# A change to a kernel

A Trainium2 kernel in raw Bass. Each change is traced through the code before it is run; then its result is given, and at the end why.

## The inputs

From the reference program:

~~~python
D_MODEL = 2048
BATCH = 1
SEQ = 256
DEPTH = 1
DEC_BATCH = 8
DEC_SEQ = 4
PAST_LEN = 1024
PAGE_SIZE = 128
A_HEADS = 8
A_DQK = 128
A_DV = 256
A_QK_W = A_HEADS * A_DQK
A_V_W = A_HEADS * A_DV
A_CHUNK = 64
GATE_CAP = 15.0
B_HEADS = 16
B_Q_LORA = 512
B_KV_LORA = 512
B_NOPE = 128
B_ROPE = 64
B_QK = B_NOPE + B_ROPE
B_V = 128
ROPE_THETA = 10000.0
Q_BLOCK = 128
ATTN_SCALE = B_QK ** -0.5
D_FF = 5632
CONV_W = 3
EPS = 1e-6
IN_SPLITS = (A_QK_W, A_QK_W, A_V_W, A_V_W, A_HEADS, A_HEADS, B_Q_LORA, B_KV_LORA, B_ROPE, D_MODEL, D_MODEL)
D_IN = sum(IN_SPLITS)
kernel_name = 'hybrid_mlstm_mla_convffn_step'
~~~

The reference program's inputs, by name, type and shape:

~~~text
x_prompt: float32 [1, 256, 2048]
x_sample: float32 [8, 4, 2048]
cache_kv_latent: float32 [1, 80, 128, 512]
cache_k_rope: float32 [1, 80, 128, 64]
state_mlstm_C: float32 [1, 8, 8, 128, 256]
state_mlstm_n: float32 [1, 8, 8, 128]
state_mlstm_m: float32 [1, 8, 8]
state_conv: float32 [1, 8, 2, 11264]
page_table: int32 [8, 8]
g_attn_norm: float32 [1, 2048]
w_in: float32 [1, 2048, 11344]
b_gates: float32 [1, 16]
g_q_a: float32 [1, 512]
w_uq: float32 [1, 512, 16, 192]
g_qk_nope_q: float32 [1, 128]
g_qk_rope_q: float32 [1, 32]
g_kv_a: float32 [1, 512]
w_uk: float32 [1, 512, 16, 128]
w_uv: float32 [1, 512, 16, 128]
g_qk_nope_k: float32 [1, 128]
g_qk_rope_k: float32 [1, 32]
g_mlstm_out: float32 [1, 2048]
w_branch_a: float32 [1, 2048, 2048]
w_branch_b: float32 [1, 2048, 2048]
w_out: float32 [1, 2048, 2048]
g_ffn_norm: float32 [1, 2048]
w_up: float32 [1, 2048, 11264]
w_conv: float32 [1, 3, 11264]
b_conv: float32 [1, 11264]
w_down: float32 [1, 5632, 2048]
~~~

## The kernel

This version passes the check below. Parts that the changes do not touch are left out, as marked.

~~~python
from contextlib import ExitStack
import math
import numpy as np
import concourse.bass as bass
from concourse import mybir
F32 = mybir.dt.float32
F32R = mybir.dt.float32r
I32 = mybir.dt.int32
ALU = mybir.AluOpType
ACT = mybir.ActivationFunctionType
AX = mybir.AxisListType
P = 128
D = 2048
KC = D // P
S_P, NB, S_S = 256, 8, 4
N_S = NB * S_S
# ... lines 17 to 19 left out
NPG = PAST // PAGE
NPOOL = 80
AH, DQK, DV = 8, 128, 256
BH, QL, KVL, NOPE, ROPE, BV = 16, 512, 512, 128, 64, 128
LC = KVL // P
# ... lines 25 to 47 left out
    def div(self, n, add=0, mul=1):
# ... lines 49 to 53 left out
def need(eng, sem, value):
    if isinstance(value, int) and value < 1:
        return
    eng.wait_ge(sem, value)
class Own:
    def __init__(self, sem):
        self.sem, self.count = sem, At(0)
# ... lines 61 to 70 left out
def constants():
    parts, at, n = [], {}, 0
# ... lines 73 to 78 left out
        at[name] = (n, a.shape[0], a.shape[1])
# ... lines 80 to 92 left out
    same = q // S_S == s // S_S
# ... lines 94 to 107 left out
    half = ROPE // 2
# ... lines 109 to 116 left out
    parts, at, n = [], {}, 0
# ... lines 118 to 124 left out
def build(nc, A, O):
# ... lines 126 to 131 left out
    def sem(name):
        phase_sems.append(nc.alloc_semaphore(name=name))
        return phase_sems[-1]
# ... lines 135 to 147 left out
    with ctx:
        bank = [ctx.enter_context(nc.psum_tensor(f"bank{i}", [P, 512], F32)) for i in range(8)]
# ... lines 150 to 159 left out
        def arena(name, shape, at, dt=F32):
# ... lines 161 to 175 left out
        ones = C("ones")
# ... lines 177 to 181 left out
        def store(eng, dst, src, add=1):
# ... lines 183 to 215 left out
        def block(pe, n, z, xH, xL, width=P, kc=KC, first=True, last=True, ready=None):
# ... lines 217 to 227 left out
            for k in range(kc):
                lo = ws["lo"][:, n.mod(2), k * P:k * P + width]
                mm = pe.matmul(out, lo, xH(k), start=False, stop=last and k == kc - 1)
# ... lines 231 to 235 left out
        c_new = sb(kept, "c_new", [N_S, KVL])
# ... lines 237 to 252 left out
        nm = {x: lasting("nm_" + x) for x in ("sq", "sum", "rt", "r", "y", "hi", "lo")}
        nm_calls = [0]
        def norm_parts(ph, tag):
            return dict(sq=sb(ph, "sq" + tag, [P, 2, T]), r=sb(ph, "r" + tag, [P, T]), y=sb(ph, "y" + tag, [P, 2, T]))
        class Norm:
# ... lines 258 to 263 left out
            def add(self, pe, c):
                pe.wait_ge(nm["sq"], self.c0 + c + 1)
                pe.matmul(self.ps[:, 0:T], ones, self.buf["sq"][:, c % 2, :], start=c == 0,
                          stop=c == self.n - 1).then_inc(nm["sum"], 1)
            def tensor(self, pe):
                for c in range(self.n):
                    self.add(pe, c)
            def scalar(self, act, ready=lambda c: None):
                for c in range(self.n):
# ... lines 273 to 275 left out
                    act.activation(self.buf["sq"][:, c % 2, :], self.src[:, c, :], ACT.Square).then_inc(nm["sq"], 1)
                act.wait_ge(nm["sum"], self.c0 + self.n)
                need(act, nm["y"], self.c0)
                act.activation(self.buf["r"][:], self.ps[:, 0:T], ACT.Sqrt, scale=1.0 / (self.n * P), bias=eps).then_inc(nm["rt"], 1)
# ... lines 280 to 283 left out
            def vector(self, dve):
                dve.wait_ge(nm["rt"], self.k0 + 1)
# ... lines 286 to 315 left out
        HB = BH // 2
        W0 = ROPE + 2 * AH
        h2 = ROPE // 2
        with ExitStack() as heads:
# ... lines 320 to 324 left out
            c_tok = sb(heads, "c_tok", [P, 3, KVL])
# ... lines 326 to 330 left out
            u_reg = arena("u_reg", [P, 2, 2, KVL], 2 * XB + WB)
# ... lines 332 to 336 left out
            rw = sb(heads, "rw", [P, 3 * P])
            rb = sb(heads, "rb", [P, T])
            ssx = sb(heads, "ssx", [P, 3])
            rc = sb(heads, "rc", [P, T])
            gq = sb(heads, "gq", [P, 2])
            krg = sb(heads, "krg", [P, 3, W0])
            rot = sb(heads, "rot", [P, 4, 3, h2])
# ... lines 344 to 346 left out
            t2_, s_sb = rb, rc[:, 0:S_P]
            x_tok = x_reg[:].rearrange("p (t d) -> p t d", t=3)
            qT = x_reg[:, 0:BH * T].rearrange("p (h t) -> p h t", h=BH)
            sqq = x_reg[:, BH * T:BH * T + 4 * T].rearrange("p (s t) -> p s t", s=4)
            xT = xT_reg[:].rearrange("p (k t) -> p k t", k=KC)
            qr = xT_reg[:, 0:HB * T].rearrange("p (h t) -> p h t", h=HB)
            sqk = xT_reg[:, HB * T:HB * T + 4 * T].rearrange("p (s t) -> p s t", s=4)
            sqr = xT_reg[:, (HB + 4) * T:(HB + 6) * T].rearrange("p (s t) -> p s t", s=2)
            smp = xT_reg[:, (HB + 6) * T:(HB + 6) * T + BH * N_S].rearrange("p (h s) -> p h s", h=BH)
            cqH, cqL = (qlat[:].rearrange("p k b o h s -> p (k b o h s)")[:, i * LC * T:(i + 1) * LC * T].rearrange("p (k t) -> p k t", k=LC) for i in range(2))
            sqc = c_tok[:].rearrange("p t c -> p (t c)")[:, 0:LC * T].rearrange("p (k t) -> p k t", k=LC)
# ... lines 358 to 364 stand in the diff
            ho = u_reg[:, 0].rearrange("p s c -> p (s c)").rearrange("p (s a c) -> p s a c", s=2, a=2)
            def B2(name):
                o, r, n = where2[name]
                return cp[0:r, o:o + n]
            cosT, sinT, perm, onecol = (B2(x) for x in ("cosT", "sinT", "perm", "onecol"))
            cos, sin = (C(x).rearrange("p (t d) -> p t d", t=3) for x in ("cos", "sin"))
# ... lines 371 to 374 left out
            gates_in, id_in, cp_in, rows_zero, rows_in, vec_t, vec_in = (sem(x) for x in ("gates_in", "id_in", "cp_in", "rows_zero", "rows_in", "vec_t", "vec_in"))
            x_in = [sem(f"x_in{t}") for t in range(3)]
            x_t, x_cp, x_one, x_ss, x_rt, x_rc, x_rw, x_rb, x_re, x_y, x_H, x_L = (
                sem("x_" + x) for x in ("t", "cp", "one", "ss", "rt", "rc", "rw", "rb", "re", "y", "H", "L"))
            xT_out, xH_out, xL_out = sem("xT_out"), sem("xH_out"), sem("xL_out")
            c_land = [sem(f"c_land{s}") for s in range(4)]
            c_done = sem("c_done")
# ... lines 382 to 391 stand in the diff
                sem("k_" + x) for x in ("mm", "sq", "smp", "sum", "add", "rt", "rc", "new", "nadd", "nrt"))
            u_t, u_ev, u_q, u_ab, u_abt, u_h, u_l = (sem("uk_" + x) for x in ("t", "ev", "q", "ab", "abt", "h", "l"))
            v_mm, v_ev = sem("vv_mm"), sem("vv_ev")
            e_s, e_sc, e_sm, e_mx, e_ex, e_rc, e_nm, e_t, e_tev, e_o, e_oev = (
                sem("e_" + x) for x in ("s", "sc", "sm", "mx", "ex", "rc", "nm", "t", "tev", "o", "oev"))
            def slot_of(i):
                return (N0 + i) % 4
            def landed(eng, i):
                eng.wait_ge(c_land[slot_of(i)], 16 * (i // 4 + 1))
# ... lines 401 to 406 stand in the diff
                @blk.sync
                def _(sp):
                    sp.dma_start(cst[:, 0:NID], table_dram[:, 0:NID]).then_inc(id_in, 16)
                    sp.dma_start(x_tok[0:N_S, 2, :], A["x_sample"].rearrange("b s d -> (b s) d")).then_inc(x_in[2], 16)
                    for t in range(2):
                        sp.dma_start(x_tok[:, t, :], A["x_prompt"][0, t * P:(t + 1) * P]).then_inc(x_in[t], 16)
# ... lines 413 to 419 left out
                    def small(n):
# ... lines 421 to 425 left out
                        sp.dma_start(slot[:, :, 0:ROPE], w_in_v[:, :, O_KR:O_KR + ROPE]).then_inc(w_landed[0], 16)
                        sp.dma_start(slot[:, :, ROPE:W0], w_in_v[:, :, O_I:O_I + 2 * AH]).then_inc(gates_in, 16)
# ... lines 428 to 480 left out
                    for p in range(PAIRS):
# ... lines 482 to 487 left out
                def _(pe):
# ... lines 489 to 501 left out
                    for t, (t0, n) in enumerate(TILES):
                        mm = pe.matmul(bank[7][:, t0:t0 + n], rw[0:n, t * P:(t + 1) * P], ident[0:n, 0:n], start=True, stop=True)
                    mm.then_inc(x_rb, 1)
                    for c in range(3, KC):
                        turn_x(c)
                    def half(n, k):
# ... lines 508 to 511 left out
                    for k in range(KC):
                        pe.wait_ge(x_L, k + 1)
                        for n in range(2):
                            if k == 0:
                                pe.wait_ge(w_hi, n + 1)
                            half(n, k)
                    for n in range(2):
                        pe.wait_ge(w_lo, n + 1)
                        for k in range(KC):
                            mm = pe.matmul(bank[n][:, 0:T], ws["lo"][:, n, k * P:(k + 1) * P], xnH[:, k, :], start=False, stop=k == KC - 1)
                        mm.then_inc(w_done, 1)
                    def latent_sums(i, b):
                        for c in range(LC):
                            pe.wait_ge(z_free[c], i + 1)
                            mm = pe.matmul(b[:, 0:T], ones, sqc[:, c, :], start=c == 0, stop=c == LC - 1)
                        mm.then_inc(a_sum, 1)
# ... lines 528 to 533 left out
                    def queries(p):
# ... lines 535 to 537 left out
                        def product(out, w, wl):
                            for k in range(LC):
                                pe.matmul(out, w(k), cqH[:, k, :], start=k == 0, stop=False)
                                pe.matmul(out, w(k), cqL[:, k, :], start=False, stop=False)
                                mm = pe.matmul(out, wl(k), cqH[:, k, :], start=False, stop=k == LC - 1)
                            return mm
                        for a in range(2):
# ... lines 545 to 547 left out
                            else:
                                pe.wait_ge(q_sq, h - 3)
                            cols = slice(a * NOPE, (a + 1) * NOPE)
                            product(bank[(h + 1) % 4][:, 0:T], lambda k: w_[:, k, cols], lambda k: wl[:, k, cols]).then_inc(q_mm, 1)
                        if p == 1:
                            pe.wait_ge(a_rt, 2)
                        need(pe, q_rsq, p - 1)
                        product(bank[4 + p % 2][:, 0:T], lambda k: w_[:, k, 2 * NOPE:], lambda k: wl[:, k, 2 * NOPE:]).then_inc(c_done, 1)
                    def turned(p):
                        pe.wait_ge(q_ra, p + 1)
                        if p == 0:
                            pe.wait_ge(kg_ev, 2)
                        need(pe, q_t2, p)
                        pe.matmul(bank[6][:, 0:T], perm, ra(p), start=True, stop=True).then_inc(q_pm, 1)
                    def squares(p):
# ... lines 563 to 576 stand in the diff
                    pe.wait_ge(x_cp, KC)
                    pe.wait_ge(cst_in, 16)
                    pe.wait_ge(cp_in, 16)
                    pe.wait_ge(cq_lo, 1)
                    for p in range(PAIRS):
                        queries(p)
# ... lines 583 to 591 left out
                    def keys(h):
                        landed(pe, KCH + h // 4)
                        if h < 2:
                            pe.wait_ge(q_sq, (13, 16)[h])
# ... lines 596 to 598 left out
                        for k in range(LC):
                            mm = pe.matmul(bank[1 - h % 2][:, 0:T], w_[:, k, h % 4 * P:(h % 4 + 1) * P], ckvT[:, k, :], start=k == 0, stop=k == LC - 1)
                        mm.then_inc(k_mm, 1)
                    def flip(h):
                        if h < 2:
                            pe.wait_ge(q_sq, 14 + h)
# ... lines 605 to 610 left out
                    def absorb(j):
                        pe.wait_ge(u_ev, 4 * j + 4)
                        need(pe, u_ab, j)
                        if j == 0:
                            pe.wait_ge(s_rt, 2)
                            pe.wait_ge(m_q, 1)
                        for g in range(4):
                            mm = pe.matmul(bank[6][g * N_S:(g + 1) * N_S, :], smp[:, 4 * j + g, :], ukT[g], start=True, stop=True)
                        mm.then_inc(u_q, 1)
# ... lines 620 to 625 left out
                    def key_sums(i):
# ... lines 627 to 629 left out
                        mm = pe.matmul(b[:].rearrange("p (a s) -> p a s", a=2), ones, sqk[:, 2 * i % 4:2 * i % 4 + 2, 0:S_P], start=True, stop=True)
                        mm.then_inc(k_sum, 1)
# ... lines 632 to 638 left out
                    for h in range(BH + 3):
                        if h < BH:
                            keys(h)
                        if h == 0:
                            turned(PAIRS - 1)
                            squares(PAIRS - 1)
                        if h == 1:
                            pe.wait_ge(kg_d, 1)
# ... lines 647 to 659 stand in the diff
                            flip(h - 2)
                        if h == 2:
                            pe.wait_ge(s_ev, 1)
                            pe.wait_ge(q_t2, PAIRS)
                            for t in range(2):
                                tr = pe.transpose(bank[6][:, t * P:(t + 1) * P], s_sb[:, t * P:(t + 1) * P], ident)
                            tr.then_inc(s_t, 1)
                            pe.wait_ge(m_rt, 1)
                            pe.wait_ge(q_rot, PAIRS)
                            pe.matmul(bank[5][0:ROPE, 0:HB * N_S], ident[:, ROPE:], qr[:, :, S_P:], start=True, stop=True).then_inc(m_sh, 1)
                            latent_rows(0)
                        if h == 3:
                            pe.wait_ge(r_sq, 1)
                            pe.wait_ge(m_qr, 2)
                            pe.matmul(bank[5][:, 0:S_P], ones[0:ROPE, :], sqkr[0:ROPE, 0:S_P], start=True, stop=True).then_inc(r_sum, 1)
# ... lines 675 to 684 left out
                    def new_keys():
                        pe.wait_ge(k_smp, BH)
                        need(pe, k_add, PAIRS - 1)
                        b = bank[4][0:N_S, 0:BH]
                        pe.matmul(b, sqkr[0:ROPE, S_P:T], ones[0:ROPE, 0:BH], start=True, stop=False)
                        for h in range(BH):
                            mm = pe.matmul(b[:, h:h + 1], sqkS[:, h, :], ones[:, 0:1], start=False, stop=h == BH - 1)
                        mm.then_inc(k_new, 1)
                    def values_of(g, t):
                        landed(pe, VCH + g)
                        u = 2 * g + t
                        if u < 2:
                            pe.wait_ge(k_sq, BH - u)
                        else:
                            pe.wait_ge(v_ev, u - 1)
                        w_ = chunk_of(VCH + g, 512)
                        for k in range(LC):
                            mm = pe.matmul(bank[t][:], ckvT[:, k, t * P:(t + 1) * P], w_[:, k, :], start=k == 0, stop=k == LC - 1)
                        mm.then_inc(v_mm, 1)
                    def scores(p):
                        for a in range(2):
# ... lines 706 to 708 left out
                            elif h < 4:
                                pe.wait_ge(k_add, PAIRS)
# ... lines 711 to 713 left out
                        for t, (c0, c1) in enumerate(((0, P), (P, 3 * P))):
# ... lines 715 to 717 left out
                            for a in range(2):
                                h = 2 * p + a
                                at = slice(a * ROPE, (a + 1) * ROPE)
                                mm = pe.matmul(bank[2 + h % 4][:, c0:c1], qr[at, p, t * P:(t + 1) * P], kr2[at, 0:c1 - c0], start=False, stop=True)
                                if t == 1:
                                    mm.then_inc(e_s, 1)
# ... lines 724 to 731 left out
                    def values(h):
# ... lines 733 to 736 left out
                        need(pe, e_oev, h)
                        cols = slice(h * BV, (h + 1) * BV)
                        pe.matmul(bank[7][:, 0:S_P], vv[:, 0, cols], pT[:, h % 2, 0:S_P], start=True, stop=False)
                        pe.matmul(bank[7][:, P:S_P], vv[:, 1, cols], pT[:, h % 2, S_P:], start=False, stop=True).then_inc(e_o, 1)
                    def step(p):
                        turn_p(2 * p)
# ... lines 743 to 752 stand in the diff
                    absorbed(3)
                    new_keys()
                    scores(0)
                    values_of(1, 0)
                    values_of(1, 1)
                    scores(1)
                    for p in range(PAIRS):
# ... lines 760 to 762 left out
                def _(act):
# ... lines 764 to 800 left out
                    def root(i, b):
                        act.wait_ge(a_sum, i + 1)
                        need(act, a_n, LC * i)
                        act.activation(rc[:], b[:, 0:T], ACT.Sqrt, scale=1.0 / QL, bias=eps).then_inc(a_rt, 1)
# ... lines 805 to 828 left out
                    uq_high(1)
                    act.wait_ge(q_g, 2)
                    act.wait_ge(xT_out, 16)
                    def queries(p):
                        for a in range(2):
                            h = 2 * p + a
# ... lines 835 to 841 stand in the diff
                        need(act, q_c, p - 1)
                        act.activation(y[:, p % 2, :], bank[4 + p % 2][:, 0:T], ACT.Copy, scale=gq[:, 1:2]).then_inc(q_ra, 1)
                        act.activation(sqr[:, p % 2, :], bank[4 + p % 2][:, 0:T], ACT.Square).then_inc(q_rsq, 1)
                    for p in range(PAIRS):
                        queries(p)
                        if p + 2 < PAIRS:
                            uq_high(p + 2)
                        if p == 0:
# ... lines 850 to 856 left out
                            act.activation(gate_tok[:], krg[:, :, ROPE:], ACT.Copy)
# ... lines 858 to 868 left out
                    def high_part(j):
                        act.wait_ge(u_abt, j + 1)
                        for k in range(LC):
                            q_ = bank[7][:, k * P:(k + 1) * P].rearrange("p (g b s) -> p b g s", g=4, b=NB)
                            act.activation(qlat[:, k, :, 0, 4 * j:4 * j + 4, :], q_, ACT.Copy).then_inc(u_h, 1)
# ... lines 874 to 881 left out
                    for h in range(BH):
                        keys(h)
                        if h == 0:
                            act.wait_ge(q_ind, PAIRS)
                            act.activation(s_sb, bank[7][:, 0:S_P], ACT.Copy).then_inc(s_ev, 1)
                        if h == 1:
                            act.wait_ge(m_sum, 1)
                            act.activation(smr[:], bank[5][:].rearrange("p (h s) -> p h s", h=BH), ACT.Sqrt, scale=1.0 / BQK, bias=eps).then_inc(m_rt, 1)
# ... lines 890 to 892 left out
                        if h == 2:
                            act.wait_ge(s_t, 1)
                            q_ = bank[6][:, 0:2 * P].rearrange("p (t g j) -> p t g j", t=2, g=4)[:, :, :, 0:4]
                            for t in range(2):
                                act.activation(rq[:, t, :].rearrange("p (j g) -> p g j", g=4), q_[:, t], ACT.Sqrt, scale=1.0 / BQK, bias=eps).then_inc(s_rt, 1)
# ... lines 898 to 910 left out
                    for i in range(PAIRS - 2, PAIRS):
# ... lines 912 to 915 left out
                    def values_of(g, t):
                        act.wait_ge(v_mm, 2 * g + t + 1)
                        act.activation(vv[:, t, g * 512:(g + 1) * 512], bank[t][:], ACT.Copy).then_inc(v_ev, 1)
# ... lines 919 to 935 left out
                    values_of(0, 0)
                    high_part(3)
                    values_of(0, 1)
# ... lines 939 to 942 left out
                    values_of(1, 0)
                    values_of(1, 1)
                    for p in range(PAIRS):
                        turned_p(2 * p)
                        if p:
                            out(2 * p - 1)
                        turned_p(2 * p + 1)
                        if p + 1 < PAIRS:
                            exps(2 * p + 2)
# ... lines 952 to 970 stand in the diff
                        pool.tensor_copy(sqkS[:, h, :], sqk[:, h % 4, S_P:]).then_inc(k_smp, 1)
                @blk.vector
                def _(dve):
                    dve.memset(rows[:], 0.0).then_inc(rows_zero, 1)
                    dve.memset(ssx[:], 1.0).then_inc(x_one, 1)
                    dve.memset(krg[:], 0.0).then_inc(kg_z, 1)
# ... lines 977 to 981 left out
                    dve.tensor_copy(rw[:].rearrange("p (t m) -> p t m", t=3), ssx[:].unsqueeze(2).broadcast_to([P, 3, P])).then_inc(x_rw, 1)
# ... lines 983 to 985 left out
                    dve.scalar_tensor_tensor(gq[:, 0:1], vec[:, G_NQ:G_NQ + 1], SCALE, vec[:, G_NK:G_NK + 1], ALU.mult, ALU.mult).then_inc(q_g, 1)
                    dve.scalar_tensor_tensor(gq[:, 1:2], vec[:, G_RQ:G_RQ + 1], SCALE, vec[:, G_RK:G_RK + 1], ALU.mult, ALU.mult).then_inc(q_g, 1)
# ... lines 988 to 1001 left out
                    def latent(i, dst, gain):
                        dve.wait_ge(a_rt, i + 1)
                        dve.reciprocal(rc[:], rc[:]).then_inc(a_rc, 1)
                        dve.wait_ge(a_rc, i + 1)
                        for c in range(LC):
                            dve.scalar_tensor_tensor(dst[:, c, :], dst[:, c, :], vec[:, gain + c:gain + c + 1], rc[:], ALU.mult, ALU.mult).then_inc(a_n, 1)
# ... lines 1008 to 1027 left out
                    def rotated(p):
                        dve.wait_ge(q_ra, p + 1)
                        dve.tensor_tensor(qr[:, p, :], y[:, p % 2, :], cosT, ALU.mult).then_inc(q_c, 1)
                        dve.wait_ge(q_pm, p + 1)
                        need(dve, q_rot, p)
                        dve.tensor_tensor(t2_[:], bank[6][:, 0:T], sinT, ALU.mult).then_inc(q_t2, 1)
                        dve.wait_ge(q_t2, p + 1)
                        dve.wait_ge(q_c, p + 1)
                        dve.tensor_tensor(qr[:, p, :], qr[:, p, :], t2_[:], ALU.add).then_inc(q_rot, 1)
                    def key_rope():
                        dve.wait_ge(kg_ev, 2)
                        k1, k2 = krg[:, :, 0:h2], krg[:, :, h2:ROPE]
                        for j, (x, w) in enumerate(((k1, cos), (k2, sin), (k2, cos), (k1, sin))):
                            dve.tensor_tensor(rot[:, j], x, w, ALU.mult).then_inc(kg_m, 1)
                        dve.wait_ge(kg_m, 4)
                        dve.tensor_tensor(krr[:, :, 0:h2], rot[:, 0], rot[:, 1], ALU.subtract).then_inc(kg_r, 1)
                        dve.tensor_tensor(krr[:, :, h2:], rot[:, 2], rot[:, 3], ALU.add).then_inc(kg_r, 1)
# ... lines 1045 to 1054 left out
                    for p in range(PAIRS):
                        rotated(p)
                        if p + 3 < PAIRS:
# ... lines 1058 to 1061 left out
                    dve.wait_ge(m_rt, 1)
                    dve.reciprocal(smr[:], smr[:]).then_inc(m_rc, 1)
                    dve.wait_ge(m_rc, 1)
                    dve.tensor_tensor(smp, qT[:, :, S_P:], smr[:], ALU.mult).then_inc(m_q, 1)
                    sr_ = smr[0:ROPE].rearrange("p (x a) s -> p x a s", a=2)
                    qs_ = qrS[:].rearrange("p (x a) s -> p x a s", a=2)
                    dve.tensor_tensor(qs_[:, :, 0, :], qr[0:ROPE, :, S_P:], sr_[:, :, 0, :], ALU.mult).then_inc(m_qr, 1)
                    dve.wait_ge(m_sh, 1)
                    dve.tensor_tensor(qs_[:, :, 1, :], bank[5][0:ROPE, 0:HB * N_S].rearrange("p (x s) -> p x s", x=HB), sr_[:, :, 1, :], ALU.mult).then_inc(m_qr, 1)
# ... lines 1071 to 1078 left out
                    def key_norm(i):
                        dve.wait_ge(k_sum, i + 1)
                        dve.tensor_tensor(rkb[:, 2 * i:2 * i + 2, :], bank[4 + i % 2][:].rearrange("p (a s) -> p a s", a=2),
                                          ssrb[:].unsqueeze(1).broadcast_to([P, 2, S_P]), ALU.add).then_inc(k_add, 1)
# ... lines 1083 to 1086 left out
                    def low_part(j):
                        for k in range(LC):
                            q_ = bank[7][:, k * P:(k + 1) * P].rearrange("p (g b s) -> p b g s", g=4, b=NB)
# ... lines 1090 to 1118 left out
                    def soft(h):
                        s_ = sm[:, h % 4, :]
# ... lines 1121 to 1153 left out
        with ExitStack() as ph:
            NJ = NPG + 1
            HQ = BH * S_S
            HALF = NPG // 2
            GC = 512
# ... lines 1159 to 1177 left out
            sq = sb(ph, "sq_n", [P, 2, GC])
            qrC = krr2[0:ROPE, 0:2, 1, :]
            rT = sb(ph, "rT", [ROPE, 2, P])
            sqr = sb(ph, "sqr_n", [P, 2, ROPE])
            scn = sb(ph, "scn", [N_S, NB, BH, S_S])
            gap = sb(ph, "gap", [P, (ARENA - nc.sbuf_base) % 4096 // 4])
            latf = sb(ph, "latf", [P, 2, NPG, KVL + ROPE])
# ... lines 1185 to 1188 left out
            sc = sb(ph, "sc_s", [P, 2, NJ, HQ])
# ... lines 1190 to 1245 left out
            with nc.Block() as blk:
                @blk.sync
                def _(sp):
# ... lines 1249 to 1279 left out
                    sp.wait_ge(f_o, NJ * (NB - 1))
# ... lines 1281 to 1293 left out
                def _(pe):
                    def turn(b, j):
# ... lines 1296 to 1299 left out
                        for k in range(LC):
                            pe.transpose(bank[4][:, k * P:(k + 1) * P], latf[:, b.mod(2), j, k * P:(k + 1) * P], ident)
                        pe.transpose(bank[7][0:ROPE, 0:P], latf[:, b.mod(2), j, KVL:], ident).then_inc(f_t, 1)
                    def keys(b, j):
# ... lines 1304 to 1308 left out
                        for g in range(KG):
# ... lines 1310 to 1315 left out
                            cols = slice(c0, c1)
                            out = key_bank(g)[:, 0:c1 - c0]
                            if g == 0:
                                pe.matmul(out[:, parts(s)[0]], rT[:, a, :], qrC[:, s, :], start=True, stop=False, skip_group_check=True)
                            for k in range(LC):
                                h, lo = latH[:, a, k * P:(k + 1) * P], latL[:, a, k * P:(k + 1) * P]
                                pe.matmul(out, h, ukH[:, k, cols], start=g > 0 and k == 0, stop=False, skip_group_check=g == 0)
                                pe.matmul(out, h, ukL[:, k, cols], start=False, stop=False, skip_group_check=g == 0)
                                mm = pe.matmul(out, lo, ukH[:, k, cols], start=False, stop=k == LC - 1, skip_group_check=g == 0)
                            mm.then_inc(n_k, 1)
# ... lines 1326 to 1338 left out
                    def spread(b):
                        pe.wait_ge(f_mw, b.of(1, 1))
                        pe.matmul(bank[6][:, P:P + HQ], mxw[:, b.mod(2), :], ident[0:HQ, 0:HQ], start=True, stop=True).then_inc(f_mb, 1)
                    def denominators(b):
                        pe.wait_ge(f_ps, b.of(1, 1))
                        pe.matmul(bank[6][0:HQ, 0:1], psums[:, b.mod(2), :], ones[:, 0:1], start=True, stop=True)
                        pe.matmul(bank[6][HQ:, 0:1], psums[:, b.mod(2), :], ones[:, 0:1], start=True, stop=True).then_inc(f_sum, 1)
                    def last_denominators(b):
                        pe.wait_ge(n_sq, KG * NPG * NB)
                        pe.wait_ge(f_ps, b.of(1, 1))
                        pe.matmul(bank[5][0:HQ, 0:1], psums[:, b.mod(2), :], ones[:, 0:1], start=True, stop=True)
                        pe.matmul(bank[5][HQ:, 0:1], psums[:, b.mod(2), :], ones[:, 0:1], start=True, stop=True).then_inc(f_sum, 1)
                    def gates(j):
                        b6 = bank[6]
                        if j == 1:
# ... lines 1354 to 1356 left out
                            pe.matmul(b6[:, AH:2 * AH], ones, nlf[:, 0, :], start=True, stop=False)
                            pe.matmul(b6[:, AH:2 * AH], up, nlf[:, 1, :], start=False, stop=True)
                            pe.matmul(b6[0:N_S, 2 * AH:3 * AH], ups, nlf[0:N_S, 2, :], start=True, stop=True)
                            pe.matmul(b6[:, 3 * AH:4 * AH], ones, nlf[:, 0, :], start=True, stop=False)
                            pe.matmul(b6[:, 3 * AH:4 * AH], ones, nlf[:, 1, :], start=False, stop=True)
# ... lines 1362 to 1375 left out
                        if j == 7:
                            pe.wait_ge(g_a, 2)
                            pe.matmul(b6[:, 64:64 + NB * AH], ones[0:N_S, :], decm[:].rearrange("p b h -> p (b h)"), start=True, stop=True)
                            pe.matmul(b6[:, 0:AH], C("four"), dif[0:N_S, 2, :], start=True, stop=True)
                            pe.matmul(b6[:, AH:3 * AH], C("four"), dif[0:N_S, 5:7, :].rearrange("p t h -> p (t h)"), start=True, stop=True).then_inc(g_pe, 1)
                    def values(b, j0, j1, last=False):
                        a = b.mod(2)
                        if last:
# ... lines 1384 to 1394 stand in the diff
                            mm = pe.matmul(bank[6][:, k * HQ:(k + 1) * HQ], ol[:, k * P:(k + 1) * P], C("pair"), start=True, stop=True)
                        mm.then_inc(f_ot, 1)
                    def batch(b, post, last):
                        for j in range(NPG):
                            if j + 1 < NPG:
                                turn(b, j + 1)
# ... lines 1401 to 1411 left out
                            if post and j == 5:
                                values(b - 1, 4, NJ)
# ... lines 1414 to 1417 left out
                    pe.transpose(bank[6][0:ROPE, 0:N_S], krr[0:N_S, 2, :], ident[0:N_S, 0:N_S]).then_inc(f_kt, 1)
# ... lines 1419 to 1427 left out
                    values(At(NB - 1), 0, NJ, last=True)
# ... lines 1429 to 1433 left out
                    for j in range(4):
                        for k in range(LC):
                            for g in range(4):
                                mm = pe.matmul(bank[j // 2][g * N_S:(g + 1) * N_S, j % 2 * P:(j % 2 + 1) * P], olat[:, k, 4 * j + g, :],
                                               uv_of(j)[:, k, g * BV:(g + 1) * BV], start=k == 0, stop=k == LC - 1)
                        mm.then_inc(f_uv, 1)
# ... lines 1440 to 1445 left out
                def _(act):
                    def hi(b, j):
                        act.wait_ge(f_t, b.of(NPG, j + 1))
                        need(act, n_k, b.of(KG * NPG, KG * (j - 1)))
                        act.activation(sqr[:, j % 2, :], latf[:, b.mod(2), j, KVL:], ACT.Square, accum_out=ssr[:, b.mod(2), j:j + 1])
                        act.activation(latH[:, j % 2, :], bank[4][:], ACT.Copy).then_inc(f_hi, 1)
                        act.activation(rT[:, j % 2, :], bank[7][0:ROPE, 0:P], ACT.Copy).then_inc(f_rt, 1)
                    def squares(b, j):
                        for g, (h0, h1) in enumerate(GROUPS):
                            act.wait_ge(n_k, b.of(KG * NPG, KG * j + g + 1))
                            part = key_bank(g)[:, 0:(h1 - h0) * NOPE]
                            if g == 0:
                                q_, k_ = parts(b.mod(2))
                                part = bank[0][:, k_]
                                if j == 0:
                                    need(act, f_o, b.of(NJ, -NJ))
                                act.activation(sc[:, b.mod(2), j, :], bank[0][:, q_], ACT.Copy).then_inc(f_fold, 1)
                            need(act, n_red, b.of(KG * NPG, KG * j + g - 1))
                            act.activation(sq[:, (j + g) % 2, 0:(h1 - h0) * NOPE], part, ACT.Square).then_inc(n_sq, 1)
# ... lines 1465 to 1467 left out
                    def exps(b):
                        a = b.mod(2)
                        act.wait_ge(f_sub, b.of(2, 2))
                        act.activation(sc[:, a, 0:NPG, :], sc[:, a, 0:NPG, :], ACT.Exp).then_inc(f_ex, 1)
                        act.activation(sc[0:N_S, a, NPG, :], sc[0:N_S, a, NPG, :], ACT.Exp).then_inc(f_ex, 1)
# ... lines 1473 to 1488 left out
                    def gates(j):
                        if j == 0:
# ... lines 1491 to 1495 left out
                            act.activation(nlf[:], nlf[:], ACT.Ln, bias=ones[:, 0:1]).then_inc(g_act, 1)
# ... lines 1497 to 1502 left out
                    act.activation(krrT[:, 0:N_S], bank[6][0:ROPE, 0:N_S], ACT.Copy).then_inc(f_neg, 1)
# ... lines 1504 to 1715 left out
        DVE_ = DV + 1
        with ExitStack() as ph:
# ... lines 1718 to 1760 left out
            with nc.Block() as blk:
# ... lines 1762 to 1788 left out
                def _(pe):
                    def step(h, j):
# ... lines 1791 to 1810 left out
                        if j == 2:
# ... lines 1812 to 1821 left out
                            for i in range(2):
                                for g in range(4):
                                    mm = pe.matmul(bank[5][g * N_S:(g + 1) * N_S, 0:DVE_], qm[:, 4 * i + g, :], Cs[:, a, 4 * i + g, :],
                                                   start=i == 0, stop=i == 1)
                            mm.then_inc(H["num"], 1)
                        if j == 3:
# ... lines 1828 to 1832 left out
                            for t in range(2):
                                mm = pe.matmul(bank[6][:, 0:DVE_], kw[:, t, :], vt[:, t, 0:DVE_], start=t == 0, stop=t == 1)
                            mm.then_inc(H["cp"], 1)
                        if j >= 4:
# ... lines 1837 to 1843 left out
                            for g in range(4):
                                at = slice(g * N_S, (g + 1) * N_S)
                                mm = pe.matmul(bank[4 + g][:, 0:DVE_], km[at, i, :], vt[at, 2, 0:DVE_], start=True, stop=True)
# ... lines 1847 to 1951 left out
                def _(dve):
                    def step(h, j):
# ... lines 1954 to 1972 left out
                            dve.tensor_tensor(sc_[:, 0:3 * P], bank[5][:, 0:3 * P], W[:, 0:3 * P], ALU.mult).then_inc(H["sc"], 1)
# ... lines 1974 to 1996 left out
                        if j == 3:
# ... lines 1998 to 2003 left out
                            for c in range(2):
                                dve.wait_ge(H["H"], h.of(2, c + 1))
                                at = bass.ds(h.of(2, c), 1)
# ... lines 2007 to 2166 left out
        QF = 2 * FC // 8
# ... lines 2168 to 2226 left out
        with nc.Block() as blk:
            @blk.sync
            def _(sp):
                def rows(q):
                    need(sp, r_t, q - 1)
                    cols = slice(q * QF * P, (q + 1) * QF * P)
# ... lines 2233 to 2264 left out
                for t, s in ((0, y_last), (1, y_mid), (2, y_last)):
                    n = TILES[t][1]
                    cols = slice((KC - 2) * P, KC * P)
# ... lines 2268 to 2273 left out
            def _(pe):
# ... lines 2275 to 2286 left out
                def first_block(n):
# ... lines 2288 to 2299 left out
                    for k in range(KC):
                        lo = ws["lo"][:, n.mod(2), k * P:(k + 1) * P]
                        mm = pe.matmul(out, lo, xnH[:, k, :], start=False, stop=k == KC - 1)
# ... lines 2303 to 2360 left out
            def _(act):
# ... lines 2362 to 2383 left out
                for g in range(2):
# ... lines 2385 to 2408 left out
                    def y_rows(c):
# ... lines 2410 to 2415 left out
                        cols = bass.ds(c.of(P, -2 * P), 2 * P)
# ... lines 2417 to 2569 left out
~~~

## The check

Each version is built for the chip and then run in the instruction-level simulator with its race detector on. The run must end, and the outputs must be finite and agree with the reference within bounds. A version can fail by a data race, a semaphore race, a deadlock, NaN or inf, wrong values, a read of memory that it has not written, or a refusal by the build. The simulator fills memory that was never written with NaN and refuses most reads of bytes that still belong to an earlier tile.

## Change 1, to the kernel above

~~~diff
--- before.py
+++ after.py
@@ -358,7 +358,6 @@
             uk2 = arena("uk2", [P, KVL], XB + BH * S_P * 4)
             uk3 = arena("uk3", [P, KVL], BH * S_P * 4)
             ukT, ab = [u_reg[:, 0, 0], u_reg[:, 0, 1], uk2[:], uk3[:]], u_reg[:, 1]
-            sqrS = rw[:, 0:HB * N_S].rearrange("p (h s) -> p h s", h=HB)
             sqkS = cqT[:].rearrange("p k t -> p (k t)")[:, 0:BH * N_S].rearrange("p (h s) -> p h s", h=BH)
             sm = c_tok[:].rearrange("p t c -> p (t c)").rearrange("p (s c) -> p s c", s=4)
             pT = u_reg[:, 1].rearrange("p s c -> p (s c)")[:, 0:2 * 3 * P].rearrange("p (s c) -> p s c", s=2)
@@ -382,10 +381,10 @@
             a_sum, a_rt, a_rc, a_n = (sem("a_" + x) for x in ("sum", "rt", "rc", "n"))
             kg_t, kg_z, kg_ev, kg_m, kg_r, kg_d = (sem("kg_" + x) for x in ("t", "z", "ev", "m", "r", "d"))
             uq_hi, uq_lo, cq_hi, cq_lo = (sem(x) for x in ("uq_hi", "uq_lo", "cq_hi", "cq_lo"))
-            q_g, q_mm, q_sq, q_ra, q_rsq, q_pm, q_c, q_t2, q_rot, q_ind, q_smp = (
-                sem("q_" + x) for x in ("g", "mm", "sq", "ra", "rsq", "pm", "c", "t2", "rot", "ind", "smp"))
-            s_ev, s_t, s_rt, s_rc, m_half, m_sum, m_rt, m_rc, m_q, m_sh, m_qr = (
-                sem("s_" + x) for x in ("ev", "t", "rt", "rc", "mhalf", "msum", "mrt", "mrc", "mq", "msh", "mqr"))
+            q_g, q_mm, q_sq, q_ra, q_rsq, q_pm, q_c, q_t2, q_rot, q_ind, q_smp, q_add = (
+                sem("q_" + x) for x in ("g", "mm", "sq", "ra", "rsq", "pm", "c", "t2", "rot", "ind", "smp", "add"))
+            s_ev, s_t, s_rt, s_rc, m_sum, m_rt, m_rc, m_q, m_sh, m_qr = (
+                sem("s_" + x) for x in ("ev", "t", "rt", "rc", "msum", "mrt", "mrc", "mq", "msh", "mqr"))
             r_t, r_sq, r_sum, r_ss, ct_t, ct_ev, cn_z, cn_h, cn_l = (
                 sem("kr_" + x) for x in ("t", "sq", "sum", "ss", "ctt", "ctev", "cnz", "cnh", "cnl"))
             k_mm, k_sq, k_smp, k_sum, k_add, k_rt, k_rc, k_new, k_nadd, k_nrt = (
@@ -401,6 +400,7 @@
             def chunk_of(i, width):
                 return stage[:, slot_of(i), 0:LC * width].rearrange("p (k m) -> p k m", k=LC)
             PAIRS = BH // 2
+            LATE_V = {1: (2, 0), 3: (2, 1), 4: (3, 0), 5: (3, 1)}
             def uq_part(which, p):
                 return ws[which][:, (p + 1) % 2, 0:LC * GW].rearrange("p (k m) -> p k m", k=LC)
             with nc.Block() as blk:
@@ -563,14 +563,8 @@
                         for a in range(2):
                             h = 2 * p + a
                             g, j = h % 4, h // 4
-                            pe.wait_ge(q_sq, h + 1)
-                            pe.matmul(bank[7][g * N_S:(g + 1) * N_S, 0:S_P], onecol[:, 31 - j:63 - j], sqq[:, h % 4, 0:S_P], start=j == 0, stop=False)
-                        pe.wait_ge(q_rsq, p + 1)
-                        for a in range(2):
-                            h = 2 * p + a
-                            g, j = h % 4, h // 4
-                            at = slice(a * ROPE, (a + 1) * ROPE)
-                            mm = pe.matmul(bank[7][g * N_S:(g + 1) * N_S, 0:S_P], onecol[at, 31 - j:63 - j], sqr[at, p % 2, 0:S_P], start=False, stop=j == 3)
+                            pe.wait_ge(q_add, h + 1)
+                            mm = pe.matmul(bank[7][g * N_S:(g + 1) * N_S, 0:S_P], onecol[:, 31 - j:63 - j], sqq[:, h % 4, 0:S_P], start=j == 0, stop=j == 3)
                         mm.then_inc(q_ind, 1)
                     def ra(p):
                         return y[:, p % 2, :]
@@ -647,13 +641,8 @@
                             for t, (t0, n) in enumerate(TILES):
                                 tr = pe.transpose(bank[4][:, t0:t0 + n], krr2[0:n, t].rearrange("p a e -> p (a e)"), ident[0:n, 0:n])
                             tr.then_inc(r_t, 1)
-                            pe.wait_ge(q_smp, 3 * PAIRS)
-                            b = bank[5][:].rearrange("p (x a s) -> p x a s", a=2, s=N_S)
-                            pe.matmul(bank[5][:], ones, smp.rearrange("p h s -> p (h s)"), start=True, stop=False)
-                            for a in range(2):
-                                at = slice(a * ROPE, (a + 1) * ROPE)
-                                need(pe, m_half, a)
-                                pe.matmul(b[:, :, a, :], ones[at, :], sqrS[at], start=False, stop=a == 1).then_inc((m_half, m_sum)[a], 1)
+                            pe.wait_ge(q_smp, BH)
+                            pe.matmul(bank[5][:], ones, smp.rearrange("p h s -> p (h s)"), start=True, stop=True).then_inc(m_sum, 1)
                         if h >= 6 and h % 4 == 2:
                             absorb(h // 4 - 1)
                         if 2 <= h < BH + 2:
@@ -743,10 +732,10 @@
                         if p:
                             values(2 * p - 1)
                         turn_p(2 * p + 1)
-                        if p < 4:
-                            values_of(2 + p // 2, p % 2)
                         if p + 2 < PAIRS:
                             scores(p + 2)
+                        if p in LATE_V:
+                            values_of(*LATE_V[p])
                         values(2 * p)
                     values_of(0, 0)
                     values_of(0, 1)
@@ -835,7 +824,7 @@
                             act.wait_ge(q_mm, h + 1)
                             act.activation(qT[:, h, :], bank[(h + 1) % 4][:, 0:T], ACT.Copy, scale=gq[:, 0:1])
                             need(act, q_ind, p - 1)
-                            need(act, q_smp, 3 * (p - 1))
+                            need(act, q_smp, 2 * (p - 1))
                             act.activation(sqq[:, h % 4, :], bank[(h + 1) % 4][:, 0:T], ACT.Square).then_inc(q_sq, 1)
                         act.wait_ge(c_done, p + 1)
                         need(act, q_pm, p - 1)
@@ -952,19 +941,26 @@
                             exps(2 * p + 3)
                             scaled(2 * p + 2)
                             scaled(2 * p + 3)
-                        if p < 4:
-                            values_of(2 + p // 2, p % 2)
+                        if p in LATE_V:
+                            values_of(*LATE_V[p])
                         out(2 * p)
                     out(BH - 1)
                 @blk.gpsimd
                 def _(pool):
                     for p in range(PAIRS):
+                        pool.wait_ge(q_sq, 2 * p + 2)
+                        pool.wait_ge(q_rsq, p + 1)
+                        for a in range(2):
+                            at = slice(a * ROPE, (a + 1) * ROPE)
+                            q_ = sqq[at, (2 * p + a) % 4, :]
+                            if a:
+                                need(pool, q_smp, 2 * p)
+                                pool.wait_ge(q_add, 2 * p + 1)
+                            pool.tensor_tensor(q_, q_, sqr[at, p % 2, :], ALU.add).then_inc(q_add, 1)
                         for a in range(2):
                             h = 2 * p + a
-                            pool.wait_ge(q_sq, h + 1)
+                            pool.wait_ge(q_add, 2 * p + 2)
                             pool.tensor_copy(smp[:, h, :], sqq[:, h % 4, S_P:]).then_inc(q_smp, 1)
-                        pool.wait_ge(q_rsq, p + 1)
-                        pool.tensor_copy(sqrS[:, p, :], sqr[:, p % 2, S_P:]).then_inc(q_smp, 1)
                     pool.wait_ge(c_done, PAIRS)
                     for h in range(BH):
                         pool.wait_ge(k_sq, h + 1)
@@ -1384,11 +1380,15 @@
                             pe.wait_ge(f_ex, b.of(2, 2))
                         elif j0 == 0:
                             pe.wait_ge(f_rs, b.of(1, 1))
-                        for j in range(j0, j1):
-                            n = P if j < NPG else N_S
-                            lat_ = latf[:, a, j, 0:KVL] if j < NPG else c_new[:]
+                        for j in range(j0, min(j1, NPG)):
                             half = slice(j % 2 * HQ, (j % 2 + 1) * HQ)
-                            pe.matmul(bank[6][half, :], sc[0:n, a, j, :], lat_, start=j < 2, stop=j >= NJ - 2).then_inc(f_o, 1)
+                            pe.matmul(bank[6][half, :], sc[:, a, j, :], latf[:, a, j, 0:KVL], start=j < 2, stop=j >= NPG - 2).then_inc(f_o, 1)
+                        if j1 == NJ:
+                            for x in range(2):
+                                cols = slice(x * KVL // 2, (x + 1) * KVL // 2)
+                                mm = pe.matmul(bank[6][x * HQ:(x + 1) * HQ, cols], sc[0:N_S, a, NPG, :], c_new[:, cols], start=False, stop=True,
+                                               skip_group_check=True)
+                            mm.then_inc(f_o, 1)
                     def turn_out(b):
                         pe.wait_ge(f_ol, b.of(1, 1))
                         for k in range(LC):
~~~

### Trace

1. Hunks in order.
 - Hunk 1 drops `sqrS`, a view of `rw`.
 - Hunk 2 adds semaphore `q_add` and drops `m_half`.
 - Hunk 3 adds `LATE_V`.
 - Hunk 4: `squares(p)` on PE waits on `q_add` and issues one matmul per head into bank 7 instead of two.
 - Hunk 5: the sample sum is a single matmul of `ones` and `smp` into bank 5, behind `q_smp` 16.
 - Hunk 6: PE `step` moves `values_of` after `scores(p + 2)` and to steps 1, 3, 4, 5 (banks 0 and 1, `v_mm`, `v_ev`).
 - Hunk 7: ACT needs `q_smp` at 2*(p-1).
 - Hunk 8: ACT `values_of` follows `LATE_V`; Pool adds `sqr` into `sqq` in place, then copies into `smp`.
 - Hunk 9: the latent `values` in bank 6 splits the new-token product by column halves.

2. Names and space. `sqrS` was written by Pool and read by the removed `sqrS[at]` matmul; no printed line uses it or `m_half` afterwards. The tuple of q names has twelve targets and twelve strings; the s tuple has ten and ten. One semaphore goes and one comes, and no buffer is added. Omitted lines cannot be checked for stray uses.

3. Arithmetic of the in-place add. For head 2p+a, `at` is partitions 64a to 64a+63. `sqr[at, p % 2, :]` holds that head's 64 rope squares and `sqq[:, h % 4, :]` its 128 nope squares. After the add, a sum over 128 partitions gives nope plus rope. Previously the same sum came from two matmuls. The slot is (2p+a)%4, equal to h%4. Each operand has 64 partitions and 288 columns, all in SBUF with matching start partitions. The Trainium skill bars GpSimd from PSUM only, and neither tensor is there. In and out are the same elements, so there is no shifted overlap.

4. Pool counts. Pair 0: Pool waits `q_sq` 2 and `q_rsq` 1, adds head 0 (`q_add` 1), waits 1, adds head 1 (2), waits 2, then copies both (`q_smp` 1, 2). Pair 3: waits `q_sq` 8 and `q_rsq` 4, adds to 7; the second add needs `q_smp` 6 and `q_add` 7, reaching 8. Pair 7 ends at `q_add` 16 and `q_smp` 16. Could two `q_add` increments be in flight together? The a=1 add waits on the a=0 add, and the next pair's a=0 add follows copies behind `pool.wait_ge(q_add, 2 * p + 2)`. Could `q_smp` increments of two pairs mix? The copies of pair p sit behind `need(pool, q_smp, 2 * p)`. Within a pair the two copies may overlap, but the waits use even values only. Closed.

5. Q7 cores. The Trainium skill's GPSIMD page warns that consecutive Pool instructions do not order different cores. The copy reads all 128 partitions, of which 64 were added; it waits on `q_add` at the pair's full count, which covers both adds. Closed.

6. Reuse of `sqq` and `sqr`. At pair p ACT rewrites slots last used by pair p-2. PE's reads are covered by `need(act, q_ind, p - 1)`: at p=2 it wants 1, which is `squares(0)`. Pool's adds and copies are covered by `q_smp` 2*(p-1): at p=2 it wants 2, all of pair 0. ACT's `sqr[:, p % 2, :]` write comes later in the same queue, so both of its old readers are done: Pool's adds precede the copies through a semaphore, and PE no longer reads `sqr`. First writes at p=0 and 1 have needs of -2 and 0, which are skipped. Closed.

7. Read by PE. `pe.wait_ge(q_add, h + 1)` for even h passes once that slot's add is done, while Pool may be adding to the other slot h+1; different bytes. Pool's copy reads the columns from `S_P` beside PE's read of `0:S_P`, read against read. In bank 7 quadrant g gets j=0 with start and j=3 with stop, one matmul per j, heads 0, 4, 8, 12 for g=0. A start in quadrant 1 clears only its own quadrant, as the Trainium skill's PSUM page states. Closed.

8. Does the `q_rsq` wait removed from `squares` lose an order on banks 4 and 5? Bank 5 holds pair 7's rope product, read by ACT up to `q_rsq` 8. Pool waited for `q_rsq` 8 before `q_add` 15, and PE waits for `q_add` 16 in `squares(7)` before bank 5 is written at h==1. Bank 4 is covered likewise. The sample sum waits `q_smp` 16, which equals 2*8. `m_sum` rises once and ACT waits for 1. The matmul covers 512 columns, exactly one bank. Closed.

9. Cycle? Pool's pair p needs `q_rsq` p+1, hence `c_done` p+1 from PE `queries(p)`. ACT pair p needs only `squares(p-2)` and Pool's pair p-2. PE's `queries(p)` needs `q_sq` h-3 and `q_rsq` p-1. Every edge points to earlier pairs or to the same pair's product; the final `squares(PAIRS - 1)` needs only completed ACT work. The loop body between `queries(p)` calls is left out, so where `squares` sits there is not printed. No printed cycle.

10. `LATE_V`. Order is (2,0), (2,1), (3,0), (3,1), so u = 4, 5, 6, 7, in the same order as before. Waits are `v_ev` 3, 4, 5, 6, each the drain of the same bank two products earlier. ACT waits `v_mm` 5, 6, 7, 8 in order. Head 8 is the first to read columns 1024 on: `values(8)` is in step 4, after (2,1) of step 3. Head 12 is in step 6, after (3,1) of step 5. The wait on `v_ev` in `values` is in left-out lines, so its threshold cannot be checked; a per-group count would be 6 and 8, both available in time.

11. Does placing `values_of` behind `scores(p + 2)` block? ACT before its own `values_of` in step p handles `turned_p`, `out(2p-1)`, `exps(2p+2)`, `exps(2p+3)`, `scaled(2p+2)` and `scaled(2p+3)`. Those exps use scores of pair p+1, issued a step earlier. `scores(p+2)` reuses banks 2 + h%4 of pair p, whose turns already precede it in PE order. Then PE issues `values_of` and `values(2p)`, and ACT does its copy then `out(2p)`: matching order. Steps 6 and 7 have no entry on either engine. Scores use banks 2 to 5, values bank 7, so banks 0 and 1 show no new printed conflict.

12. Bank 6 latent product. NJ = 9, NPG = 8, HQ = 64. Pages 0 to 7 alternate halves, start at j=0 and 1, stop at 6 and 7. Then x=0 adds new-token columns 0:256 to partitions 0:64, and x=1 adds columns 256:512 to partitions 64:128. Operands: `sc[0:N_S, a, NPG, :]` is 32 by 64, `c_new[:, cols]` 32 by 256, output 64 by 256. These are legal shapes. Each column gets the new term once, provided the halves are summed later; `C("pair")` acts on `ol`, and both halves get the same denominators from `denominators`, so the sum is linear.

13. Does start=False after stop=True lose the sum? The Trainium skill's PSUM page says last_mm has no effect and bits stay set until a later first_mm in that bank and quadrant. The pages set bits on all 512 columns in both halves, and no start stands between j=7 and these two matmuls. `skip_group_check=True`, already used elsewhere, covers the closed group. Accumulation holds.

14. Counts of `f_o`. `values(b, 0, 4)` gives 4, `values(b, 4, NJ)` gives 4+1, the last call 8+1; all total 9, matching `b.of(NJ, -NJ)` and `NJ * (NB - 1)`. The x=0 matmul has no increment, but the TensorE page states matmuls complete in program order, so x=1's increment covers it. Page increments keep their old numbers. Closed.

15. Weighing. No fault is found in printed lines. The riskiest new access is Pool's in-place add to `sqq` against ACT's rewrite and PE's read; `need(act, q_smp, 2 * (p - 1))` and `pe.wait_ge(q_add, h + 1)` close it. The remainder rests on hidden waits, chiefly in `values` and the sync queue. The forecast is a pass.

Verdict before the run: it passes the check (chance of passing: 85 in 100).

### Result

The version passed the check. It also gave the right result on a Trainium2 chip.

## Why change 1 passed

A near version failed with a data race:

~~~text
RaceCondition: Serialization hazard (Pool instruction with Q7 core 0 reading SBUF partitions 64-79 then Pool instruction with Q7 core 4 reading SBUF partitions 64-79): the earlier instruction is Pool instruction #7 and engine Pool is only synchronized with Pool instructions through #6 when the current instruction issues; two Q7 cores both reading, or both writing, the same 16 SBUF partitions at the same time can corrupt data and hang the Pool engine (seen on trn2 hardware). Make the Pool engine wait for the earlier instruction's completion before it issues the current one.
Earlier instruction:
[cut]
~~~

From that version to this one:

~~~diff
--- before.py
+++ after.py
@@ -954,8 +954,11 @@
                             at = slice(a * ROPE, (a + 1) * ROPE)
                             q_ = sqq[at, (2 * p + a) % 4, :]
+                            if a:
+                                need(pool, q_smp, 2 * p)
+                                pool.wait_ge(q_add, 2 * p + 1)
                             pool.tensor_tensor(q_, q_, sqr[at, p % 2, :], ALU.add).then_inc(q_add, 1)
                         for a in range(2):
                             h = 2 * p + a
-                            pool.wait_ge(q_add, h + 1)
+                            pool.wait_ge(q_add, 2 * p + 2)
                             pool.tensor_copy(smp[:, h, :], sqq[:, h % 4, S_P:]).then_inc(q_smp, 1)
                     pool.wait_ge(c_done, PAIRS)
~~~

The most fragile place is the Pool loop that replaces the `sqrS` copy. The add for `a` = 1 has operands on partitions 64 to 127, so its Q7 cores, counted from the start partition, give core 0 partitions 64-79. `tensor_copy(smp[:, h, :], sqq[:, h % 4, S_P:])` starts at 0 and gives the same partitions to core 4.

In the near version the first copy of a pair waited `q_add` at `h + 1` = 2p+1, which only the first add meets. The second add could still be running. The message shows that order: core 0 on 64-79, then core 4 on 64-79, with Pool synchronized through #6 and not #7. Likely #6 and #7 are the two adds and the current instruction is the first copy; the message does not name lines. `pool.wait_ge(q_add, 2 * p + 2)` removes that pair.

The reverse order is an earlier pair's copies (core 4) followed by the next `a` = 1 add (core 0). `need(pool, q_smp, 2 * p)` closes it; a run without that line alone is not run. The deciding rule, that two cores must not read or write the same 16 partitions together, comes from the message. The GPSIMD page warns only of stale reads across cores.

The trace in hindsight. The forecast was right, but the deciding hazard was not examined. Steps 4 and 5 quote the waits that matter, yet step 5 tests only whether the copy sees the added data, and step 4 only counts. Neither notes that the `a` = 1 add puts core 0 on 64-79 while the copy uses core 4. Step 15 names ACT's rewrite and PE's read as the riskiest place, closed by other lines.

Step 9 is false in "ACT pair p needs only": ACT also waits `q_mm` h+1, `c_done` p+1, `q_pm` p-1 and `q_c` p-1. It is also false that the final `squares(PAIRS - 1)` needs only completed ACT work: it waits `q_add` 15 and 16, which Pool's adds raise.

Step 14's `values(b, 0, 4)` rests on left-out lines, as does step 10's threshold in `values`. The pass settles these and the unprinted place of `squares` in step 9.

To carry over. When Pool instructions with different start partitions touch the same SBUF partitions, map each one's Q7 cores from its own start and check for a completion wait in both directions, across loop trips too, even where both only read.
